# A change to a kernel

A Trainium2 kernel in Tile. Each change is traced through the code before it is run; then its result is given, and at the end why.

## The inputs

From the reference program:

~~~python
D_MODEL = 2048
BATCH = 1
SEQ = 256
DEPTH = 1
CHUNK = 64
LEFT_CHUNKS = 8
BAND = (LEFT_CHUNKS + 1) * CHUNK
MEM_LEN = 256
A_HEADS = 16
A_HEAD_DIM = 64
A_WIDTH = A_HEADS * A_HEAD_DIM
MAX_REL = 128
B_HEADS = 16
QK_NOPE = 128
QK_ROPE = 64
V_HEAD = 128
Q_LORA = 512
KV_LORA = 512
ROPE_THETA = 10000.0
B_WIDTH = B_HEADS * V_HEAD
Q_BLOCK = 128
X_HEADS = 4
X_HEAD_DIM = D_MODEL // X_HEADS
D_FF = 5504
N_BRANCH = 2
IN_SPLITS = (A_WIDTH, 2 * A_WIDTH, 3 * A_WIDTH, 3 * A_WIDTH + Q_LORA,
             3 * A_WIDTH + Q_LORA + KV_LORA + QK_ROPE)
IN_COLS = 3 * A_WIDTH + Q_LORA + KV_LORA + QK_ROPE + N_BRANCH * D_MODEL
ALPHA = (2.0 * DEPTH) ** 0.25
BETA = (8.0 * DEPTH) ** -0.25
LN_EPS = 1e-5
RMS_EPS = 1e-6
NEG_INF = -1e30
kernel_name = 'hybrid_chunked_mla_macaron_deepnorm'
~~~

The reference program's inputs, by name, type and shape:

~~~text
x: float32 [1, 256, 2048]
mem: float32 [1, 256, 2048]
ffn1_w_in: float32 [1, 2048, 11008]
ffn1_w_out: float32 [1, 5504, 2048]
ln_ffn1_g: float32 [1, 2048]
ln_ffn1_b: float32 [1, 2048]
w_in: float32 [1, 2048, 8256]
gate_bias: float32 [1, 4096]
rel_bias: float32 [1, 16, 257]
q_a_norm: float32 [1, 512]
w_q_b: float32 [1, 512, 3072]
kv_a_norm: float32 [1, 512]
w_kv_b: float32 [1, 512, 4096]
w_o_a: float32 [1, 1024, 2048]
w_o_b: float32 [1, 2048, 2048]
w_out: float32 [1, 2048, 2048]
ln_mix_g: float32 [1, 2048]
ln_mix_b: float32 [1, 2048]
mem_ln_g: float32 [1, 2048]
mem_ln_b: float32 [1, 2048]
w_xq: float32 [1, 2048, 2048]
w_xkv: float32 [1, 2048, 4096]
w_xo: float32 [1, 2048, 2048]
ln_x_g: float32 [1, 2048]
ln_x_b: float32 [1, 2048]
ffn2_w_in: float32 [1, 2048, 11008]
ffn2_w_out: float32 [1, 5504, 2048]
ln_ffn2_g: float32 [1, 2048]
ln_ffn2_b: float32 [1, 2048]
~~~

## The kernel

This version passes the check below. Parts that the changes do not touch are left out, as marked.

~~~python
import math
from contextlib import ExitStack, nullcontext
import concourse.bass as bass
import concourse.tile as tile
from concourse import mybir
from concourse.masks import make_identity
from concourse._compat import with_exitstack
F32 = mybir.dt.float32
F32R = mybir.dt.float32r
I32 = mybir.dt.int32
U16 = mybir.dt.uint16
AF = mybir.ActivationFunctionType
# ... lines 13 to 15 left out
P = 128
# ... lines 17 to 34 left out
B_HEADS, NOPE, ROPE, V_DIM = 16, 128, 64, 128
X_HEADS, X_DIM = 4, 512
# ... lines 37 to 72 left out
class Kernel:
    def __init__(self, ctx, tc, t, out):
        self.tc, self.nc, self.t, self.out = tc, tc.nc, t, out
        def pool(name, bufs=1, **kw):
            return ctx.enter_context(tc.tile_pool(name=name, bufs=bufs, **kw))
        self.const = pool("const")
        self.wraw = pool("wraw", 3)
        self.whi = pool("whi", UNITS)
# ... lines 81 to 85 left out
        self.ps_mm = pool("ps_mm", 4, space=PSUM)
# ... lines 87 to 90 left out
        self.cut = self.early = False
# ... lines 92 to 96 left out
    def act(self, tags):
        return Act([self.block(g, (P, 4, 2, S), F32R) for g in tags])
    def w2(self, shape=(P, 512), dt=F32):
        return self.work.tile(list(shape), dt, tag="w2", bufs=6, name=self.name("w2"))
    def w1(self, shape=(P, S), dt=F32):
        return self.work.tile(list(shape), dt, tag="w1", bufs=6, name=self.name("w1"))
    def sm(self, tag, n, dt=F32, bufs=None):
        return self.small.tile([P, n], dt, tag=tag, name=self.name(tag), **({"bufs": bufs} if bufs else {}))
    def mm_tile(self):
        return self.ps_mm.tile([P, 512], F32, tag="mm", name=self.name("mm"))
    def at_tile(self):
        return self.ps_at.tile([P, 512], F32, tag="at", name=self.name("at"))
    def vec(self, name, j):
        return self.vecs[:, VEC[name][0] + j:VEC[name][0] + j + 1]
    def add(self, fn, *weights, held=0, prio=0):
        self.items.append((fn, weights, held, prio))
    def prio(self, offset):
        return self.tc.high_priority(offset=offset) if offset else nullcontext()
    def collect(self, build, *args):
        kept, self.items = self.items, []
        build(*args)
        got, self.items = self.items, kept
        return got
    def weave(self, main, side, prio=SOON):
        for i in range(len(main) + 1):
            for f in side.get(i, ()):
                self.add(f, prio=prio, held=main[i][2] if i < len(main) else 0)
            if i < len(main):
                self.items.append(main[i])
    def run(self):
        queue = [w if isinstance(w, (tuple, Sums)) else (w, None) for _, ws, _, _ in self.items for w in ws]
        ready, nxt, live = [], 0, 0
        def slots(w):
            return 0 if isinstance(w, tuple) and w[1] else 1
        raws, sums = {}, {}
        def fetch(i):
            if i not in raws:
                ap = queue[i].ap if isinstance(queue[i], Sums) else queue[i][0]
                raws[i] = self.raw_tile()
                with self.tc.issue_after(self.sent.ins) if self.sent is not None else nullcontext():
                    self.last_load = self.nc.sync.dma_start(raws[i][:, :ap.shape[1]], ap)
            return raws[i]
        def form_sums(i):
            if i < len(queue) and isinstance(queue[i], Sums) and i not in sums:
                raw, home = fetch(i), queue[i].stage
                sums[i] = self.weight_sums(raw, queue[i].m, self.block(home, (P, 2048)) if home else self.raw_tile())
        def load(i):
            w = queue[i]
            raw = fetch(i)
            form_sums(i)
            if isinstance(w, Sums):
                n = 4 * w.m
                got = self.halves(raw[:, w.m:n], *self.unit()), self.halves(
                    sums[i][:, :n], *(self.block(g, (P, 2048), F32R) for g in w.tags))
            else:
                ap, tags = w
                hi, lo = (self.block(g, (P, 2048), F32R) for g in tags[:2]) if tags else self.unit()
                with self.tc.issue_after(self.ln_act.ins) if tags and "turned" in tags else nullcontext():
                    got = self.halves(raw[:, :ap.shape[1]], hi, lo)
            form_sums(i + 1)
            if self.early and i + 1 < len(queue):
                fetch(i + 1)
            return got
        def early(w):
            return not isinstance(w, Sums) and w[1] is not None and "early" in w[1]
        def ahead(need, held):
            if nxt < need:
                return True
            n = sum(not early(w) for w in queue[need:nxt])
            return (nxt < need + 5 and (early(queue[nxt]) or n < 2)
                    and held + live + slots(queue[nxt]) <= UNITS)
        done, highs = 0, []
        for fn, ws, held, prio in self.items:
            need = done + len(ws)
            while nxt < len(queue) and ahead(need, held):
                live += slots(queue[nxt])
                ready.append(load(nxt))
                highs.append(self.last_hi)
                nxt += 1
            got = [ready.pop(0) for _ in ws]
# ... lines 177 to 182 stand in the diff
        two = [v.rearrange("p (a m) -> p a m", a=2) for v in (t[:, :2 * m], raw[:, m:3 * m])]
        self.nc.vector.tensor_tensor(two[0], two[1], raw[:, :m].unsqueeze(1).to_broadcast([P, 2, m]), ALU.add)
        for a, b in ((2, 0), (3, 2)):
            self.nc.vector.tensor_tensor(t[:, a * m:a * m + m], t[:, b * m:b * m + m],
                                         raw[:, a * m:a * m + m], ALU.add)
        return t
    def split(self, src, hi, lo):
        copied = self.nc.scalar.copy(hi, src)
        self.nc.vector.tensor_tensor(lo, src, hi.bitcast(F32), ALU.subtract)
        return copied
    def halves(self, src, hi, lo):
        n = src.shape[1]
        for c in range(0, n, 1024):
            d = min(c + 1024, n)
            self.last_hi = self.nc.scalar.copy(hi[:, c:d], src[:, c:d])
        with self.tc.issue_after(self.chain.ins) if self.chain is not None else nullcontext():
            self.last_lo = self.nc.vector.tensor_tensor(lo[:, :n], src, hi[:, :n].bitcast(F32), ALU.subtract)
        return hi, lo
    def mm_wide(self, ps, w, x, kts=range(KT), c=0):
        n = len(kts)
        hi, lo = ([v[:, c + j * P:c + (j + 1) * P] for j in range(n)] for v in w)
        for j, kt in enumerate(kts):
            self.nc.tensor.matmul(ps, hi[j], x.both(kt), start=(j == 0), stop=False)
        for j, kt in enumerate(kts):
            self.last_mm = self.nc.tensor.matmul(ps[:, :S], lo[j], x.at(0, kt), start=False, stop=(j == n - 1))
    def total(self, ps, out=None, scale=1.0):
        t = self.w1()
        if scale == 1.0:
            self.nc.scalar.copy(t, ps[:, S:])
            self.nc.vector.tensor_tensor(t if out is None else out, t, ps[:, :S], ALU.add)
        else:
            self.nc.scalar.mul(t, ps[:, S:], scale)
            self.nc.vector.scalar_tensor_tensor(t if out is None else out, ps[:, :S], scale, t, ALU.mult, ALU.add)
        return t
    def mm_tok(self, ps, tt, w, x, kts, start, stop, c=0, m=512):
        n = len(kts)
        for wi in range(2):
            for j, kt in enumerate(kts):
                for xi in range(2 - wi):
                    self.last_mm = self.nc.tensor.matmul(
                        ps, x.at(xi, kt)[:, tt * P:(tt + 1) * P], w[wi][:, j * 512 + c:j * 512 + c + m],
                        start=(start and j + wi + xi == 0), stop=(stop and j == n - 1 and wi == 1),
                    )
    def mm_pair(self, ps, w, n, x, kts, first, last):
        for wi in range(2):
            for j, kt in enumerate(kts):
                for tt in range(2):
                    for g in range(2):
                        c = (2 * j + g) * n
                        for xi in range(2 - wi):
                            self.last_mm = self.nc.tensor.matmul(
                                ps[tt, g][:, :n], x.at(xi, kt)[:, tt * P:(tt + 1) * P], w[wi][:, c:c + n],
                                start=first and j + wi + xi == 0, stop=last and j == len(kts) - 1 and wi == 1,
                            )
    def sum_forms(self, x, k, out):
        nc = self.nc
        v, f = self.w2((P, 2, S)), self.w2((P, 4, P))
        nc.vector.tensor_tensor(v, x.blk(0, k, 2).bitcast(F32), x.blk(1, k, 2).bitcast(F32), ALU.add)
        (a11, a21), (a12, a22) = ((v[:, i, :P], v[:, i, P:]) for i in range(2))
        for j, (a, b, op) in enumerate(((a21, a22, ALU.subtract), (f[:, 0], a11, ALU.subtract),
                                        (a12, f[:, 1], ALU.add), (a11, a21, ALU.subtract))):
            nc.vector.tensor_tensor(f[:, j], a, b, op)
        if isinstance(out, list):
            for j in range(4):
                self.split(f[:, j], out[j][:, 0], out[j][:, 1])
        else:
            self.split(f, out[:, 0], out[:, 1])
    def forms_step(self, e, homes, c, x, fresh=True):
        def fn():
            if homes[c] is None:
                out = [self.w1((P, 2, P), F32R) for _ in range(4)]
                e[c] = [[out[j][:, a] for a in (0, 1)] for j in range(4)]
            else:
                tag, k = homes[c]
                if k == 0 and fresh or tag not in e:
                    e[tag] = self.block(tag, (P, 2, 2, 4, P), F32R)
                out = e[tag][:, k]
                e[c] = [[out[:, a, j, :] for a in (0, 1)] for j in range(4)]
            self.sum_forms(x(), 2 * c, out)
        return fn
# ... lines 263 to 308 left out
    def ln_T(self, h, mr, tt, ln, xT, qs=range(4)):
        nc = self.nc
        mean, r, nb = mr
        for q in qs:
# ... lines 313 to 317 left out
            ps = self.at_tile()
# ... lines 319 to 376 left out
    def start(self):
        nc, t = self.nc, self.t
        xT = self.act(["T0", "T1", "T2", "T3"])
        warm = self.at_tile()
        for _ in range(WARM):
            nc.tensor.matmul(warm[:, :P], self.ones, self.ones, start=True, stop=True)
        ps, qs, fx = self.group_tiles(0), {}, {}
# ... lines 384 to 389 left out
        for k in range(KT // 2):
# ... lines 391 to 405 left out
            if k in AT_FIRST:
                if not qs:
                    qs.update((a, self.group_tile(1)) for a in range(4))
# ... lines 409 to 431 left out
        return self.wraw.tile([P, 2048], F32, tag="raw", name=self.name("raw"))
    def unit(self):
        return (self.whi.tile([P, 2048], F32R, tag="hi", name=self.name("hi")),
                self.wlo.tile([P, 2048], F32R, tag="lo", name=self.name("lo")))
    def ffn(self, tag, xT, st, first=None, steps=None, late=None, before=None, tags=None):
# ... lines 437 to 440 left out
        for half, nf in enumerate(F_SPLIT):
# ... lines 442 to 444 left out
            for g in range(-(-nf // 4)):
# ... lines 446 to 457 left out
                if turn and n < 4:
                    turn[5] = turn.pop(6)
# ... lines 460 to 471 left out
            if end and late:
                self.add(lambda: setattr(self, "cut", True))
# ... lines 474 to 495 left out
    def out_pair(self, bank, src, g, nk, x, at, fx, scale, st, sums_in=SUM_HOME):
        nc, h = self.nc, self.h
        ps, qs = {}, {}
# ... lines 499 to 512 left out
    def group_tile(self, j):
        return self.at_tile() if j % 2 else self.mm_tile()
    def group_tiles(self, j):
        return {(tt, g): self.group_tile(j) for tt in range(2) for g in range(2)}
    def pair_group(self, bank, src, n, nk, x, at, fx, ps, qs, then=None, sums_in=SUM_HOME):
        steps = -(-nk // 2)
        sums = [c for c in range(steps) if c in at]
        for c in range(steps):
            kts = range(2 * c, min(2 * c + 2, nk))
            ap = src[:, kts[0] * 2 * n:(kts[-1] + 1) * 2 * n]
            if c in at:
                def fn(w, c=c):
                    if c == sums[0]:
                        qs.update((a, self.group_tile(bank + 1)) for a in range(4))
# ... lines 527 to 549 left out
    def first_group(self, tag, xT, before, ps, fx):
        t = self.t
        kept = {}
        def part(tt, g, tags=None, held=0, keep=False, again=False):
            def fn(w=None):
                if keep:
                    kept[g] = w
                w = kept.pop(g) if again else w
                if g == 0:
                    ps[tt, 1] = self.group_tile(0)
                self.mm_tok(ps[tt, 1], tt, w, xT(), range(4 * g, 4 * g + 4), g == 0, g == 3)
            ap = t[tag + "_gate"][0, :, g * 2048:(g + 1) * 2048]
            self.add(fn, *(() if again else ((ap, tags),)), held=held)
        first = self.collect(lambda: self.skewed(
            part, (), (None, None, ("X0", "X1", "early"), ("H4", "H5"))))
        self.weave(first, dict(zip((0, 3, 4), before)))
        for g in range(4):
            def fn(w, g=g):
                for tt in range(2):
                    if g == 0:
                        ps[tt, 0] = self.group_tile(0)
# ... lines 571 to 574 left out
    def hidden(self, ps, j, g, n, hid, qs):
# ... lines 576 to 594 left out
        def turn():
            hid.blocks += self.act([f"H{g}"]).blocks
            for tt in range(2):
                self.join(s[tt], u[tt], n * P)
# ... lines 599 to 612 left out
    def out_proj(self, wname, nk, x, scale, st, steps=None, tags=None, n0=0, other=False, cut=False):
# ... lines 614 to 619 left out
        def part(n, tts, i, ps, tags=None, held=0, keep=False, again=False):
            grp = groups[i]
            def fn(w=None):
                if keep:
                    kept[i] = w
                w = kept.pop(i) if again else w
# ... lines 626 to 634 left out
                for tt in tts:
                    if i == 0:
                        ps[tt] = self.at_tile() if other and n == n0 else self.mm_tile()
# ... lines 638 to 647 left out
            self.add(fn, *(() if again else ((ap, tags),)), held=held)
# ... lines 649 to 655 left out
    def skewed(self, part, steps, tags=None):
        tags = tags or (None, None, ("X0", "X1"), ("X2", "X3"))
        held = [sum(g is None for g in tags[:j]) for j in range(5)]
        for j in range(4):
            part(0, j, tags=tags[j], held=held[j], keep=True)
        main = self.collect(lambda: [part(1, j, held=held[4] - held[j], again=True) for j in range(4)])
# ... lines 662 to 686 left out
    def join(self, s, u, n, behind=None):
        with self.tc.issue_after((behind or self.next_hi).ins):
            self.nc.scalar.copy(self.words(u, n).rearrange("p (c k) -> p k c", k=2),
                                self.words(s, n).rearrange("p (k c) -> p k c", k=2))
    def transpose_p(self, s, cols, halves=False):
        ps = self.at_tile()
# ... lines 693 to 701 left out
    def mixer(self, xT, st, steps):
# ... lines 703 to 706 left out
        def val(n, tts, g, ps, tags=None, held=0, keep=False, again=False):
            def fn(w=None):
                if keep:
                    kept[g] = w
                w = kept.pop(g) if again else w
# ... lines 712 to 722 left out
            self.add(fn, *(() if again else ((ap, tags),)), held=held)
        ps = {}
        first = self.collect(lambda: self.skewed(
            lambda tt, g, **kw: val(0, (tt,), g, ps, **kw), (),
            (None, None, ("H5", "H0", "early"), ("X0", "X1", "turned"))))
# ... lines 728 to 743 left out
                        nc.vector.tensor_tensor(g[:, tt, a, :], qs["add"][tt, a], ps[tt, a], ALU.add)
# ... lines 745 to 761 left out
                    nc.vector.tensor_tensor(l, lqs["add"][tt, k], lps[tt, k], ALU.add)
# ... lines 763 to 772 left out
        def lat_turn(k, b):
            def fn():
                if k + b == 0:
                    self.c = self.act(["X0", "X1"])
                ps = self.at_tile()
# ... lines 778 to 784 left out
                    with self.prio(SOON):
                        nc.scalar.mul(hi, p, gain)
                        nc.vector.scalar_tensor_tensor(lo, p, gain, hi.bitcast(F32), ALU.mult, ALU.subtract)
            return fn
        self.pair_group(0, t["w_lat"][0], 512, KT, xT, SUMS_IN, fx, lps, lqs, None, SUM_HOME + ("H5",))
        self.add(lat_scale, prio=SOON)
        def swap(dst, src, q=nc.sync):
            for b in range(4):
                q.dma_start(dst[32 * b:32 * b + 32], src[32 * (b ^ 1):32 * (b ^ 1) + 32])
        def kpe(w):
            both = w[0].rearrange("p (k m) -> p k m", k=KT)
            with self.prio(SOON):
                nc.scalar.copy(both[:, :, 64:], w[1].rearrange("p (k m) -> p k m", k=KT)[:, :, 64:].bitcast(F32))
            rope = self.rotation()
            ps = self.at_tile()
            for kt in range(KT):
                nc.tensor.matmul(ps, both[:, kt, :], xT().both(kt), start=(kt == 0), stop=(kt == KT - 1))
            a, b = self.total(ps), self.w1()
            for j in range(2):
                nc.gpsimd.dma_start(b[64 * j:64 * j + 64], a[64 * (1 - j):64 * (1 - j) + 64])
            nc.vector.tensor_tensor(a, a, b, ALU.add)
            c = self.w1()
            swap(c, a, nc.gpsimd)
            nc.vector.tensor_tensor(a, a, rope[:, 0, :], ALU.mult)
            nc.vector.tensor_tensor(c, c, rope[:, 1, :], ALU.mult)
            for j in range(2):
                rows = slice(64 * j, 64 * j + 64)
                nc.vector.tensor_tensor(self.krope[rows, j, :], a[rows], c[rows], ALU.add)
        self.add(kpe, t["w_kpe"][0])
        qk, sc, pt = {}, {}, {}
        oA = {}
        def a_proj(i, side=((), ())):
            def one(k):
                def fn(w):
                    ps = self.mm_tile()
                    self.mm_wide(ps, w, xT())
                    qk[i, k] = self.total(ps)
                return fn
            for k in range(2):
                self.add(one(k), t["w_qk"][i, k])
                for f in side[k]:
                    self.add(f)
        def scores(parts, spans_q):
            ps = self.at_tile()
            for c0, tt, nk in spans_q:
                for j, (q, k) in enumerate(parts):
                    nc.tensor.matmul(ps[:, c0:c0 + nk], q[:, tt * P:(tt + 1) * P], k[:, :nk],
                                     start=(j == 0), stop=(j == len(parts) - 1))
            return ps
        CAUSAL = ((0, 0, P), (P, 1, S))
        rel = {}
        def load_rel(i):
            if i == 0:
                rel["t"] = self.block("X3", (P, 2, 2, 3 * P))
            if i < A_HEADS // 2:
                b = rel["t"][:, i % 2]
                nc.gpsimd.dma_start(b, t["bias"][2 * i:2 * i + 2].rearrange("j p k -> p j k"))
                for c in (64, 320):
                    nc.gpsimd.memset(b[0:64, :, c:c + 64], NEG)
        def a_scores(i):
            def fn():
                load_rel(i + 1)
                for j in range(2):
                    bias = rel["t"][:, i % 2, j, :]
                    rows = slice(64 * j, 64 * j + 64)
                    ps = scores([(qk[i, 0][rows], qk[i, 1][rows])], CAUSAL)
                    s = self.w2()
                    with self.prio(NEAR):
                        nc.vector.scalar_tensor_tensor(s[:, :3 * P], ps[:, :3 * P], 1.0 / math.sqrt(A_DIM), bias,
                                                       ALU.mult, ALU.add)
                        self.softmax(s, SPANS)
                    sc[i, j] = s
                for j in range(2 if i + 1 < NA else 0):
                    pt[i, j] = self.w2()
                    self.planes(sc[i, j], pt[i, j], 3 * P)
            self.add(fn)
        def a_send(i):
            def fn():
                for j in range(2):
                    with self.tc.issue_after(self.last_load.ins):
# ... lines 865 to 871 stand in the diff
                    pt[i, j] = self.transpose_p(sc.pop((i, j)), (0, P, 2 * P))
            return fn
        def pv(ps, v, pT):
            nc.tensor.matmul(ps[:, :S], v(0), pT[:, :S], start=True, stop=False)
            nc.tensor.matmul(ps[:, P:S], v(1), pT[:, S:S + P], start=False, stop=True)
        def a_out(i):
            def fn():
                if i == 0:
                    oA["t"] = self.act(["H5", "X2"])
                ps = self.at_tile()
                for j in range(2):
                    c = (2 * i + j) * A_DIM
# ... lines 884 to 890 stand in the diff
            for v, k in zip(rope_part(g), range(2)):
                if k in ks:
                    nc.vector.tensor_tensor(v, v, rot[:, k:k + 1, :].to_broadcast([P, 4, S]), ALU.mult)
        def rope_add(g):
            r, sw = rope_part(g)
            nc.vector.tensor_tensor(r, r, sw, ALU.add)
        for g in range(2):
            def fn(w, g=g):
                if g == 0:
                    self.rt = self.block("T0")
                    self.rot = self.rotation()
                for j in range(4):
                    ps = self.mm_tile()
                    self.mm_wide(ps, w, self.c, range(4), j * 512)
                    self.total(ps, self.rt[:, 4 * g + j, :])
            rope_items.append((fn, (t["w_qr"][g],), 0, 0))
        def rope_first():
            self.sw = self.block("T1")
            r, sw = rope_part(0)
            swap(sw, r)
            rope_turn(self.rot, (0, 1), 0)
            rope_add(0)
        rope_items.insert(1, (rope_first, (), 0, 0))
        def rope_table():
            r, sw = rope_part(1)
            swap(sw, r, nc.gpsimd)
            nc.gpsimd.dma_start(self.sw[:, :2, :], t["rope"])
        rope_late = {1: rope_table, 3: lambda: rope_turn(self.sw[:, :2, :], (0,), 1),
                     4: lambda: rope_turn(self.sw[:, :2, :], (1,), 1), 6: lambda: rope_add(1)}
        self.add(lambda: load_rel(0))
        a_proj(0)
        NA = A_HEADS // 2
        bq, bsc, bpt, bexp, bu, bv, oB, kept = {}, {}, {}, {}, {}, {}, {}, {}
        def b_proj(h):
            def vfn(w, g=h // 4):
                if g == 0:
                    bv["t"] = self.block("X3", (P, 2, 2, 512))
                for tt in range(2):
                    ps = self.mm_tile()
                    self.mm_tok(ps, tt, w, self.c, range(4, 8), True, True)
                    (nc.scalar.copy if tt else nc.vector.tensor_copy)(bv["t"][:, g % 2, tt, :], ps)
            if h in (0, 4, 10, 14):
                self.add(vfn, t["w_v"][h // 4])
            def fn(w=None):
                if h % 2 == 0:
                    kept[h + 1] = w
                else:
                    w = kept.pop(h)
                for k in range(2):
                    ps = self.mm_tile()
                    c = h % 2 * 1024 + k * 512
                    self.mm_wide(ps, w, self.c, range(4 * k, 4 * k + 4), c)
                    bq[h, k] = self.total(ps)
            self.add(fn, *(() if h % 2 else (t["w_nope"][h // 2],)), held=h % 2)
        def b_scores(h, held):
            def fn():
                ps = scores([(bq.pop((h, 0)), bq.pop((h, 1))),
                             (self.rt[:, h // 2, :], self.krope[:, h % 2, :])], CAUSAL)
                s = self.w2()
                with self.prio(NEAR):
                    nc.vector.scalar_tensor_tensor(s[:, :3 * P], ps[:, :3 * P], float((NOPE + ROPE) ** -0.5),
                                                   self.mask, ALU.mult, ALU.add)
                    self.softmax(s, SPANS)
                bsc[h], bexp[h] = s, self.last_exp
            self.add(fn, held=held)
        def b_planes(h):
            def fn():
                if h in (0, 8):
                    bu["t"] = self.block(("H4", "T1")[h // 8], (P, 4, 512))
                u = self.rt.rearrange("p (a b) s -> p a (b s)", b=2)[:, h % 4, :] if h > 11 else bu["t"][:, h % 4, :]
                self.planes(bsc[h], u, 3 * P)
                bpt[h] = u
            return fn
        def b_send(h):
            def fn():
                with self.tc.issue_after(self.last_load.ins):
                    self.sent = self.send(bsc[h], bpt[h], 3 * P)
            return fn
        def b_join(h):
            return lambda: self.join(bsc.pop(h), bpt[h], 3 * P, bexp[min(h + 2, B_HEADS - 1)])
        def b_out(h):
            def fn():
                if h == 0:
                    oB["t"] = Act([])
                if h % 4 == 0:
                    oB["t"].blocks += self.act([("T2", "T3", "H4", "T1")[h // 4]]).blocks
                ps = self.at_tile()
                pv(ps, lambda kt: bv["t"][:, h // 4 % 2, kt, h % 4 * P:h % 4 * P + P], bpt.pop(h))
                self.split(ps[:, :S], oB["t"].at(0, h), oB["t"].at(1, h))
            return fn
        for i in range(NA):
            side = [lat_turn(i, 0)] if i < 2 else [], [lat_turn(i, 1)] if i < 2 else []
            if i > 1:
                side[0].extend(f(i - 2) for f in (a_send, a_join, a_out))
            if i + 1 < NA:
                a_proj(i + 1, side)
            else:
                self.items += rope_items[:2]
# ... lines 989 to 1000 stand in the diff
            if h > 1:
                self.add(b_join(h - 2), held=held)
            self.add(b_planes(h), held=held) if h else self.add(a_trans(NA - 1))
            if h > 0:
                self.add(b_send(h - 1), held=held)
            if h + 2 < B_HEADS:
                b_proj(h + 2)
            held = int(h % 2 == 0 and h + 2 < B_HEADS)
            if h == 0:
                self.add(a_out(NA - 1), held=1)
                self.add(b_planes(0), held=1)
            if h > 2 and h + 1 < B_HEADS:
                self.add(b_out(h - 3), held=held)
            if h in rope_late:
                self.add(lambda f=rope_late[h]: self.behind(f), held=held)
            if h in (2, 5, 8, 11):
                self.add(lambda q=h // 3: self.gb_apply(0, self.h, (q,)), held=held, prio=LATE)
        n = B_HEADS - 1
        ends = {1: [b_out(n - 3), b_send(n), b_out(n - 2)],
                2: [b_join(n - 1), b_out(n - 1)],
                3: [lambda: setattr(self, "early", False), b_join(n), b_out(n)]}
        mix, fb = Act([]), {}
        def out_a(g):
            ps = {}
            def done():
                for n in range(2):
                    for tt in range(2):
                        v = gates[2 * g + n][:, tt, 0, :]
                        nc.vector.tensor_tensor(v, v, ps[tt, n], ALU.mult)
            self.pair_group(g, t["w_o_a"][g], 512, 8, lambda: oA["t"], (), None, ps, {})
            self.add(done)
        def out_b(g):
            ps, qs = {}, {}
            def done():
                for n in range(2):
                    v = gates[2 * g + n]
                    for tt in range(2):
                        s = qs["add"][tt, n]
                        nc.vector.tensor_tensor(s, s, ps[tt, n], ALU.add)
                        nc.vector.tensor_tensor(v[:, tt, 1, :], v[:, tt, 1, :], s, ALU.mult)
                    nc.vector.tensor_tensor(v[:, :, 1, :], v[:, :, 1, :], v[:, :, 0, :], ALU.add)
                    if g == 0 or n:
                        for tt in range(2):
                            self.planes(v[:, tt, 1, :], v[:, tt, 0, :], 512)
            def send(n):
                def fn():
                    for tt in range(2):
                        v = gates[2 * g + n][:, tt]
                        with self.tc.issue_after(self.last_load.ins):
                            self.sent = self.send(v[:, 1, :], v[:, 0, :], 512)
                return fn
            def turn(n, sent=True):
                def fn():
                    mix.blocks += self.act([("X0", "X1", "T0", "X3")[2 * g + n]]).blocks
                    for tt in range(2):
                        v = gates[2 * g + n][:, tt]
                        if sent:
                            self.join(v[:, 1, :], v[:, 0, :], 512)
                            p = v[:, 0, :]
                        else:
                            p = self.group_tile(g)
                            for j in range(4):
                                nc.tensor.transpose(p[:, j * P:(j + 1) * P], v[:, 1, j * P:(j + 1) * P], self.ident)
                        hi, lo = (mix.blk(a, 8 * g + 4 * n, 4)[:, :, tt * P:(tt + 1) * P] for a in (0, 1))
                        self.split(p.rearrange("p (j q) -> p j q", j=4), hi, lo)
                return fn
            self.pair_group(g, t["w_o_b"][g], 512, KT, lambda: oB["t"], AT_YB[g], fb, ps, qs, None,
                            (("H5", "X2"), "X3"))
            self.add(done, prio=SOON)
            if g:
                return {2: [turn(0, False)], 3: [send(1)], 5: [turn(1)]}
            return {2: [send(0)], 4: [send(1)], 5: [turn(0)], 6: [turn(1)]}
        main = self.collect(lambda: out_a(0))
        self.weave(main, ends, prio=0)
        out_a(1)
        for c in (2, 4, 6):
            self.add(self.forms_step(fb, SUMS_YB, c, lambda: oB["t"]))
        side = out_b(0)
        last = {}
        main = self.collect(lambda: last.update(out_b(1)))
# ... lines 1081 to 1088 left out
    def mem_norm(self):
# ... lines 1090 to 1113 left out
        def spread():
            ps = self.at_tile()
# ... lines 1116 to 1131 left out
    def mem_kv(self, st, steps):
# ... lines 1133 to 1141 left out
                self.split(self.total(ps), e["k"].at(0, j), e["k"].at(1, j))
            self.add(fn, t["w_xk"][j])
        fx, x = {}, lambda: e["mT"]
        def val(g):
            ps, qs = {}, {}
            def done():
                if g == 0:
                    e["v"] = [self.block(f"X{tt}", (P, D)) for tt in range(2)]
                for (tt, a), s in qs["add"].items():
                    c = (2 * g + a) * 512
                    nc.vector.tensor_tensor(e["v"][tt][:, c:c + 512], s, ps[tt, a], ALU.add)
            self.pair_group(g, t["w_xv"][g], 512, KT, x, AT_XV[g], fx, ps, qs)
            self.add(done)
        def all_items():
            for j in range(4):
                key(j)
            for g in range(2):
                val(g)
            for j in range(4, KT):
                key(j)
        a, b = steps(0), steps(1)
        form = lambda c: self.forms_step(fx, SUMS_XV, c, x)
        self.weave(self.collect(all_items), {
            0: a[0] + b[0], 2: a[1], 4: a[2], 5: [form(4)], 6: b[1], 7: [form(6)], 8: b[2], 10: [form(2)]}, prio=0)
        self.add(lambda: self.gb_apply(1, self.h))
    def cross(self, xT, st, steps):
        nc, t, e = self.nc, self.t, self.mem
        q, v, sc, pt, o = {}, {}, {}, {}, {}
        fx, x = {}, lambda: o["t"]
        form = lambda c: self.forms_step(fx, SUMS_XO, c, x)
        def proj(h, side={}):
            for j in range(4):
                def fn(w, j=j):
                    if j == 0:
                        q[h] = self.act([f"H{h % 2}"])
                    ps = self.mm_tile()
                    self.mm_wide(ps, w, xT())
                    self.split(self.total(ps), q[h].at(0, j), q[h].at(1, j))
                self.add(fn, t["w_xq"][4 * h + j])
                if j in side:
                    self.add(side[j])
        def scores(h):
            def fn():
                ps = self.at_tile()
                for tt in range(2):
                    for j in range(4):
                        for k, (a, b) in enumerate(PASSES):
                            nc.tensor.matmul(ps[:, tt * S:(tt + 1) * S], q[h].at(a, j)[:, tt * P:(tt + 1) * P],
                                             e["k"].at(b, 4 * h + j), start=(j + k == 0), stop=(j == 3 and k == 2))
                s = self.w2()
                with self.prio(NEAR):
                    self.softmax(s, ((0, S), (S, 2 * S)), src=ps,
                                 scale=float(1.0 / math.sqrt(X_DIM)))
                sc[h] = s
                if h + 2 < X_HEADS:
                    pt[h] = self.w2()
                    self.planes(s, pt[h], 512)
                if h == 0:
                    values(0)
            self.add(fn)
        def values(h):
            v[h] = self.block(f"H{2 + h % 2}", (P, 2, 2, X_DIM), F32R)
            for kt in range(2):
                self.split(e["v"][kt][:, h * X_DIM:(h + 1) * X_DIM], v[h][:, 0, kt, :], v[h][:, 1, kt, :])
        def turn(h):
            def join():
                s, u = sc.pop(h), pt[h]
                self.join(s, u, 512)
                pt[h] = [self.w2(dt=F32R) for _ in range(2)]
                self.split(u.rearrange("p (t k c) -> p k t c", t=2, k=2),
                           *(v.rearrange("p (k t c) -> p k t c", t=2, k=2) for v in pt[h]))
            def send():
                with self.tc.issue_after(self.last_load.ins):
                    self.sent = self.send(sc[h], pt[h], 512)
            return {0: send, 1: lambda: values(h + 1), 2: join}
        def trans(h):
            self.add(lambda: pt.__setitem__(h, self.transpose_p(sc.pop(h), (0, S, P, S + P), True)))
        def out(h):
            def fn():
                if h == 0:
# ... lines 1222 to 1228 stand in the diff
                                             pt[h][b][:, kt * S:(kt + 1) * S],
                                             start=(kt + k == 0), stop=(kt == 1 and k == 2))
                    self.split(ps[:, :S], o["t"].at(0, 4 * h + j), o["t"].at(1, 4 * h + j))
            self.add(fn)
        proj(0)
        for h in range(X_HEADS):
            if h + 1 < X_HEADS:
                proj(h + 1, turn(h - 1) if h > 0 else {})
            else:
                self.add(lambda: values(h))
                trans(h - 1)
            scores(h)
            if h > 0:
                out(h - 1)
        last = self.collect(lambda: [f(X_HEADS - 1) for f in (trans, out)])
        last = [i[0] for i in last]
        def all_items():
            self.out_pair(0, t["w_xo"][0], 0, KT, x, SUMS_XO, fx, True, st, (("X0", "X1"), "T3"))
            self.out_proj("w_xo_r", KT, x, True, st, steps, (
                ("T0", "T1", "early"), ("T2", "T3", "early"), ("H0", "H1", "early"), ("H2", "H3", "early")), 2, True)
        self.weave(self.collect(all_items), {1: [form(2)], 2: last + [form(4)], 4: [form(6)]}, prio=0)
    def final_steps(self, st):
        nc, t, h = self.nc, self.t, self.h
        e = {}
        def load():
            e["gb"] = [self.block(f"T{j}", (P, D)) for j in range(2)]
            with self.tc.issue_after(self.last_load.ins):
                for j in range(2):
                    nc.sync.dma_start(e["gb"][j], t["gb"][3, j:j + 1, :].to_broadcast([P, D]))
        def steps(tt):
            def fn():
                mean, r, nm = self.ln_scale(st[tt], bool(tt))
                g, b = e["gb"]
                for q in (3, 0, 1, 2):
                    cs = slice(q * 512, (q + 1) * 512)
                    hs = h[tt][:, cs]
                    if tt and q < 3:
                        nc.scalar.activation(hs, hs, AF.Identity, bias=nm)
                        nc.gpsimd.tensor_tensor(hs, hs, g[:, cs], ALU.mult)
                    else:
                        nc.vector.scalar_tensor_tensor(hs, hs, mean, g[:, cs], ALU.subtract, ALU.mult)
                    n = 256 if tt and q == 2 else 512
                    for c in range(q * 512, q * 512 + 512, n):
                        hs = h[tt][:, c:c + n]
                        nc.vector.scalar_tensor_tensor(hs, hs, r, b[:, c:c + n], ALU.mult, ALU.add)
                        (nc.sync if c // n % 2 else nc.scalar).dma_start(self.out[0, tt * P:(tt + 1) * P, c:c + n], hs)
            return [fn], [], []
        return load, steps
    def build(self):
        self.setup()
        xT0, ps0 = self.start()
        x = {"T": xT0}
        xT = lambda: x["T"]
        st = [None, None]
        ln = [self.ln_steps(n, st, x) for n in ("ln_ffn1", "ln_mix", "ln_x")]
        self.ffn("ffn1", xT, st, ps0, ln[0], tags=(
            ("T0", "T1", "early"), ("T2", "T3", "early"), ("X0", "X1", "early"), ("X2", "X3", "early")))
        self.mixer(xT, st, ln[0])
        self.mem_kv(st, ln[1])
        self.cross(xT, st, ln[2])
        load, fin = self.final_steps(st)
        self.ffn("ffn2", xT, st, None, fin, load, ln[2](1))
        for f in fin(1)[0]:
            self.add(f, prio=SOON)
        self.run()
@with_exitstack
def kernel_body(ctx: ExitStack, tc: tile.TileContext, t, out):
    Kernel(ctx, tc, t, out).build()
def _feat(w):
    k, n = w.shape
    return w.reshape(k // P, P, n // P, P).transpose(2, 1, 0, 3).reshape(n // P, P, k)
def _tok(w):
    k, n = w.shape
    return w.reshape(k // P, P, n // 512, 512).transpose(2, 1, 0, 3).reshape(n // 512, P, k // P * 512)
def _pairs(u, g, n, turned):
    import numpy as np
    k, c = u.shape
    w = np.stack([m.reshape(k // P, P, c // n, n) for m in (u, g)])
    for j in range(c // n):
        for i in turned[j]:
# ... lines 1309 to 1331 left out
        at = [*SUMS_OUT[0], *(F_SPLIT[0] // 2 + c for c in SUMS_OUT[1])]
# ... lines 1333 to 1389 left out
~~~

## The check

Each version is built for the chip and then run in the instruction-level simulator with its race detector on. The run must end, and the outputs must be finite and agree with the reference within bounds. A version can fail by a data race, a semaphore race, a deadlock, NaN or inf, wrong values, a read of memory that it has not written, or a refusal by the build. The simulator fills memory that was never written with NaN and refuses most reads of bytes that still belong to an earlier tile. Tile gives a tile its slot at its first write; tiles of one tag take their slots in the order in which the code first writes them, while other ready work may be reordered; a deadlock over slots is found when the kernel is built.

## Change 1, to the kernel above

~~~diff
--- before.py
+++ after.py
@@ -177,6 +177,7 @@
             live -= sum(slots(queue[done + i]) for i in range(len(ws)))
             done = need
             self.next_hi = highs[min(done, nxt - 1)] if highs else None
+            self.now_hi = highs[done - 1] if done else None
             with self.prio(prio):
                 fn(*got)
     def weight_sums(self, raw, m, t):
@@ -865,7 +866,7 @@
                         self.sent = self.send(sc[i, j], pt[i, j], 3 * P)
             return fn
         def a_join(i):
-            return lambda: [self.join(sc.pop((i, j)), pt[i, j], 3 * P) for j in range(2)]
+            return lambda: [self.join(sc.pop((i, j)), pt[i, j], 3 * P, rot_hi[0] if rot_hi else None) for j in range(2)]
         def a_trans(i):
             def fn():
                 for j in range(2):
@@ -884,7 +885,7 @@
                     pv(ps[64 * j:64 * j + 64], lambda kt: va["t"][:, kt, c:c + A_DIM], pt.pop((i, j)))
                 self.split(ps[:, :S], oA["t"].at(0, i), oA["t"].at(1, i))
             return fn
-        rope_items = []
+        rope_items, rot_hi = [], []
         def rope_part(g):
             return (v[:, 4 * g:4 * g + 4, :] for v in (self.rt, self.sw))
         def rope_turn(rot, ks, g):
@@ -989,12 +990,13 @@
                 for f in side[0]:
                     self.add(f)
                 self.items += rope_items[2:]
+                self.add(lambda: rot_hi.append(self.now_hi))
             a_scores(i)
         b_proj(0)
         for f in (a_send, a_join, a_out):
             self.add(f(NA - 2), held=1)
+        self.add(lambda: setattr(self, "early", True), held=1)
         b_proj(1)
-        self.add(lambda: setattr(self, "early", True))
         for h in range(B_HEADS):
             held = int(h % 2 and h + 2 < B_HEADS)
             b_scores(h, held)
@@ -1222,7 +1224,7 @@
                     o["t"] = Act([])
                 o["t"].blocks += self.act([HEADS[h]]).blocks
                 for j in range(4):
-                    ps = self.at_tile()
+                    ps = self.group_tile(j if h + 1 < X_HEADS else 1)
                     for kt in range(2):
                         for k, (a, b) in enumerate(PASSES):
                             nc.tensor.matmul(ps[:, :S], v[h][:, a, kt, j * P:(j + 1) * P],
~~~

### Trace

1. Hunks in order.
 - `run` sets `self.now_hi = highs[done - 1] if done else None`.
 - `a_join` passes a fourth argument to `join`, `rot_hi[0]` or None, which sets the ScalarE order edge of the join copy. It touches w2 tiles of `sc` and `pt`.
 - `rot_hi` is created beside `rope_items`.
 - An item with no weights, held 0, fills `rot_hi` after `rope_items[2:]`.
 - The item that sets `early` moves ahead of `b_proj(1)` and gets held=1. It touches tag "raw".
 - `out(h)` in `cross` takes `ps` from tag "mm" or "at" for h = 0, 1, 2, and from "at" for h = 3.

2. Can `highs[done - 1]` be out of range? One entry is appended per load, beside `nxt += 1`, so `len(highs) == nxt`. `if nxt < need: return True` forces nxt >= need, and `done = need` runs before the new line. With done=1 and nxt=3 it reads entry 0; at the end of the queue it reads entry nxt-1. At done=0 the guard gives None. The index is always valid.

3. Which instruction reaches `rot_hi`? `rope_items` becomes [fn g=0, rope_first, fn g=1], since `insert(1, ...)` puts `rope_first` second. At i = NA-1 = 7 the first two go in, then `side[0]`, then fn g=1, then the new item. That item consumes no weight, so `now_hi` is the last hi copy of `w_qr[1]`, a return value of `nc.scalar.copy`. It is the same kind of object as `next_hi`, whose `.ins` is already used.

4. Is `rot_hi` bound when a join reads it? `a_join`'s lambda runs from `self.run()`, after `mixer` has executed the assignment, so the closure resolves. Joins 0 to 5 run as `side[0]` at i = 2..7, before the append: the list is empty, None is passed, and `behind or self.next_hi` keeps the old edge. Join 6 runs after `b_proj(0)` and gets the stored copy. Head pair 7 goes through `a_trans`.

5. Does join 6 lose an ordering that it needs? The edge was behind `next_hi` and is now behind an older ScalarE copy. The join copy reads and writes `pt` and `sc` tiles, whose producers (`planes`, `send`) are traced earlier; semaphores for tracked accesses do not come from `issue_after`. The edge points backward in trace order, to an instruction on the same engine, so by itself, with no slot wait in between, it closes no cycle. The body of `send` is left out, but it is unchanged and traced before the join.

6. Does the added item change loads? It has need=done and held=0, and `a_scores(7)` follows with held 0. The while loop simply runs one item sooner; the new fn traces nothing, so the instruction sequence is the same. No kept unit is open there, because fn g=1 has finished with its own.

7. Does the moved `early` overfill units? `b_proj(0)` stores `kept[1] = w`, so one unit stays in use until `b_proj(1)`. The moved item carries held=1, like the three before it, and `b_proj(1)` has held=1. The old item with held 0 is gone, but `b_scores(0, 0)` also has held 0, so the same loads are admitted there. Unit accounting stands.

8. What does `early` being True sooner change? The load admitted at `b_scores(0)` now also calls `fetch(i + 1)`. `wraw` has 3 slots. Fetching raw i+1 needs the slot of raw i-2, whose only readers are its `halves` copies, traced at load i-2. `if i not in raws` prevents a double fetch. Later `b_send` edges go behind this newer `last_load`, which waits only on earlier-traced work; the fetch itself goes behind `sent`, also earlier. No loop forms. The full DMA-to-split dependency stays on the tile.

9. Which banks does `out` take? `group_tile(j)` returns `at` for odd and `mm` for even j. For h=0..2: mm, at, mm, at. Both are [P, 512] F32, one 2 KiB bank. The first of six matmuls has start=True (kt+k==0), the last stop=True (kt=1, k=2); then `split` reads `ps[:, :S]`. The Trainium skill's PSUM page says `first_mm` clears its whole bank; here a bank holds a single tile and group, so no other sum is lost.

10. Can "mm" with 4 slots deadlock? Each `proj` tile is closed by `total` in its own fn. `out(0)`, `out(1)` and `out(2)` are all added before `all_items`, where `out_pair` may hold 4 mm tiles open. `out(3)` is woven at step 2, inside that span, with argument 1, so it stays on "at" as before. Even j in `out(3)` would have been the dangerous case, and `h + 1 < X_HEADS` is false at h=3. `h` is `out`'s parameter, so it is not captured late.

11. Operands: ScalarE and VectorE read PSUM in `split` as before; no shape grows and SBUF use is unchanged.

12. Weighing: no fault was found. The riskiest access is the mm bank in `out`, closed by `j if h + 1 < X_HEADS else 1`; next is the earlier raw fetch, closed by the readers of raw i-2 being traced already. The forecast is a pass.

Verdict before the run: it passes the check (chance of passing: 90 in 100).

### Result

The version passed the check. It also gave the right result on a Trainium2 chip.

## Why change 1 passed

A near version deadlocked:

~~~text
DeadlockException: Deadlock detected!
Tile mm_2076_13559 (needed by I-13560, InstMatmult from kernel.py::1230) is waiting for a slot of tag 'mm' of pool 'ps_mm' (bufs=4); all of that tag's slots are held by mm_2053_13455, mm_2054_13456, mm_2055_13457, mm_2056_13458.
Tile hi_2106_13771 (needed by I-13773, InstTensorCopy from kernel.py::198) is waiting for a slot of tag 'hi' of pool 'whi' (bufs=2); all of that tag's slots are held by hi_2098_13707, hi_2103_13743.
Tile raw_2122_13888 (needed by I-13889, InstDMACopy from kernel.py::137) is waiting for a slot of tag 'raw' of pool 'wraw' (bufs=3); all of that tag's slots are held by raw_2105_13769, raw_2112_13814, raw_2119_13857.
[cut]
~~~

From that version to this one:

~~~diff
--- before.py
+++ after.py
@@ -1225,5 +1225,5 @@
                 o["t"].blocks += self.act([HEADS[h]]).blocks
                 for j in range(4):
-                    ps = self.group_tile(j)
+                    ps = self.group_tile(j if h + 1 < X_HEADS else 1)
                     for kt in range(2):
                         for k, (a, b) in enumerate(PASSES):
~~~

The easiest place to break was `out(h)` in `cross`, which now takes some of its PSUM tiles from tag "mm". That tag has 4 slots. `out(0)`, `out(1)` and `out(2)` are added before `all_items`, after `proj` items that finish each mm tile with `total`, so slots come free for them.

`out(3)` differs. `last` is woven at index 2 of the collected items, after `out_pair(0, ...)` has begun. With bank 0, its groups likely take mm tiles and hold them until its later passes; the body of `out_pair` is left out. The line `ps = self.group_tile(j if h + 1 < X_HEADS else 1)` gives `at_tile()` for every j at h = 3.

The near version used `group_tile(j)`, so j = 0 asked for an mm tile there. Its message shows this: mm_2076 waits while mm_2053 to mm_2056 hold all 4 slots. Those four are likely the output projection's sums. Their later matmuls need `o["t"]` blocks from `out(3)`, which waits for their slot: a cycle. The waits on 'hi' and 'raw' are likely its backlog. The slot rule comes from the message and the stated behaviour of Tile, the cycle from the code.

The other edits only move the ScalarE order edge of join 6 back to an older copy and make one raw fetch earlier; both held in this run.

The trace in hindsight. The forecast was right. Step 10 decided it: it put `out(3)` inside the span of four open mm tiles and named even j there as the dangerous case, which the near version's message confirms.

Step 8 has one false claim: raw i-2's "only readers are its `halves` copies". `halves` also reads `src` in the VectorE subtract, and for a `Sums` entry `weight_sums` reads the raw tile as well. Those readers are traced too, so the conclusion stands.

Step 10's "`out_pair` may hold 4 mm tiles open" leaned on a body left out; the message supports it with four holders. Step 5 leaned on the unseen `send`. The pass settles that the moved join edge and the earlier fetch cause no deadlock in this build.

To carry over. When a tile moves to another PSUM tag, list for every call, woven ones included, which tiles of that tag are open and whether their last use depends on the new tile. Check the last head separately from the loop's other heads.
